# A change to a kernel

A Trainium2 kernel in raw Bass. Each change is traced through the code before it is run; then its result is given, and at the end why.

## The inputs

From the reference program:

~~~python
D_MODEL = 1024
BATCH = 1
SEQ = 512
DEPTH = 2
N_MIXERS = 4
HEAD_DIM = 64
ROPE_THETA = 500000.0
ROT_DIM = HEAD_DIM // 4
Q_BLOCK = 128
A_HEADS = 16
A_KV_HEADS = 4
A_WINDOW = 128
B_HEADS = 16
B_Q_RANK = 384
B_KV_RANK = 256
B_NOPE = 64
B_ROPE = 32
B_V = 64
C_HEADS = 16
C_KV_HEADS = 4
C_CMP_LEN = 32
C_CMP_STRIDE = 16
C_CMP_HIDDEN = 128
C_SEL_LEN = 64
C_N_SEL = 16
C_WINDOW = 512
D_HEADS = 8
D_SUB = 64
M_GROUPS = 4
M_PER_GROUP = 8
M_EXPERTS = M_GROUPS * M_PER_GROUP
M_TOPK = 2
M_HIDDEN = 512
LN_EPS = 1e-5
RMS_EPS = 1e-6
D_MIX = D_MODEL
N_GROUPS = 4
GROUP_WIDTH = D_MIX // N_GROUPS
N_HEADS_GROUP = GROUP_WIDTH // HEAD_DIM
CONF_KERNEL = 31
SHORT_KERNEL = 3
FFN_KERNEL = 3
D_FF = 2816
BLOCK_Q = 128
RET_CHUNK = 128
ROPE_BASE = 10000.0
NORM_EPS = 1e-6
N_IN_SLICES = 12
D_IN = N_IN_SLICES * GROUP_WIDTH
_drawn_inputs = setup_inputs
def setup_inputs(seed=0):
    out = dict(first_inputs(seed))
    for name, value in second_inputs(seed + 1).items():
        if name != "x":
            out[name + "_2"] = value
    return out
def setup_inputs(seed=0):
    import zlib
    import numpy as np
    out = dict(_drawn_inputs(seed))
    spreads = {}
    factors = {'b_q_norm': 7.01, 'b_kv_norm': 3.987, 'conf_dw_b_2': 2.848, 'conf_ln_b_2': 5.999}
    for name, (base, spread) in spreads.items():
        noise = np.random.default_rng([zlib.crc32(name.encode()), seed]).standard_normal(out[name].shape)
        drawn = base * np.exp(spread * noise) if base else spread * noise
        out[name] = jnp.asarray(drawn.astype(out[name].dtype))
    for name, factor in factors.items():
        out[name] = (out[name] * factor).astype(out[name].dtype)
    return out
~~~

## The kernel

This version passes the check below. Parts that the changes do not touch are left out, as marked.

~~~python
import math
from contextlib import ExitStack
import numpy as np
import concourse.bass as bass
from concourse import mybir
F32, BF16, I32, U32 = mybir.dt.float32, mybir.dt.bfloat16, mybir.dt.int32, mybir.dt.uint32
F32R = mybir.dt.float32r
ALU = mybir.AluOpType
ACT = mybir.ActivationFunctionType
AX = mybir.AxisListType
P = 128
SEQ = 512
D = 1024
NT = SEQ // P
ND = D // P
HD = 64
NEG = -1.0e30
DEPTH = 2
ALPHA = (2 * DEPTH) ** 0.25
LN_EPS, RMS_EPS = 1e-5, 1e-6
A_HEADS, A_KV, WINDOW = 16, 4, 128
B_HEADS, B_QR, B_KVR, B_NOPE, B_ROPE, B_V = 16, 384, 256, 64, 32, 64
GROUPS, PER_GROUP, TOPK, HIDDEN = 4, 8, 2, 512
# ... lines 24 to 40 left out
C_ID, C_ONE, C_TRISB, C_TRIRANK, C_BLK, C_RA, C_RB, C_RR = range(0, 1024, 128)
# ... lines 42 to 48 left out
C_END = C_MASKS + P
# ... lines 50 to 60 left out
    for st in starts:
# ... lines 62 to 92 left out
class Stage:
    def __init__(self, nc, name):
        self.nc, self.name, self.ctx, self.sem_ctx, self.sems = nc, name, ExitStack(), ExitStack(), []
    def sem(self, name):
        self.sems.append(self.sem_ctx.enter_context(self.nc.semaphore(f"{self.name}_{name}")))
# ... lines 98 to 111 stand in the diff
class Link:
    def __init__(self, eng, sem):
        self.eng, self.sem, self.n = eng, sem, 0
    def __call__(self, ins):
        self.n += 1
        ins.then_inc(self.sem, 1)
        self.eng.wait_ge(self.sem, self.n)
# ... lines 119 to 123 left out
class Core:
    def __init__(self, nc, a, out):
        self.nc, self.a, self.out, self.stale = nc, a, out, []
        self.resid = nc.alloc_sbuf_tensor("resid", [P, NT, D], F32)
        self.cst = nc.alloc_sbuf_tensor("cst", [P, C_END], F32)
# ... lines 129 to 132 left out
        self.ps = nc.alloc_psum_tensor("ps", [P, 8, 512], F32)
    def attention_buffers(self, st):
        self.hT, self.ring = st.sb("hT", [P, ND, SEQ]), st.sb("ring", [P, 6, 2048])
    def clear_stale(self, eng):
# ... lines 137 to 142 stand in the diff
        self.stale = []
    def const(self, at, n=P):
        return self.cst[:, at:at + n]
    @property
    def ident(self):
# ... lines 148 to 153 left out
    def __init__(self, st, name, shape):
        self.hi, self.lo = st.sb(name + "_hi", shape, F32R), st.sb(name + "_lo", shape, F32R)
# ... lines 156 to 160 left out
    def __init__(self, k, name, at):
        self.nc, self.name, self.at = k.nc, name, at
    def put(self, name, kb, shape, dt=F32):
        end = int(kb * 1024) + math.prod(shape[1:]) * (2 if dt == BF16 else 4)
        assert int(kb * 1024) % 32 == 0 and self.at + end <= self.nc.sbuf_usable_end, (name, self.at + end)
        return self.nc.alloc_sbuf_tensor_at(f"{self.name}_{name}", shape, dt, offset=self.at + int(kb * 1024))
# ... lines 167 to 300 left out
class AfterMix:
    def __init__(self, st, plan, name, gain_kb, small_kb):
        self.gain, self.shift = plan.put(name + "gain", gain_kb, [P, D]), plan.put(name + "shift", gain_kb + 4, [P, D])
        self.stats, self.mv, self.lnv, self.rs, self.eps = plan.row(small_kb, [
            (name + n, shape, F32) for n, shape in (("stats", [P, NT, 2, 6]), ("mv", [P, NT, 2]), ("lnv", [P, NT]), ("rs", [P, NT]), ("eps", [P, 1]))])
        (self.gain_in, self.out_made, self.evacuated, self.counted, self.var_ready, self.logged, self.rooted, self.gained, self.normed) = (
            st.sem(name + n) for n in ("gain_in", "out_made", "evacuated", "counted", "var_ready", "logged", "rooted", "gained", "normed_x"))
    def load_gains(self, k, sp, layer, n):
        sp.dma_start(self.gain[:, :], k.a["ln_g"][layer, n:n + 1, :].to_broadcast([P, D])).then_inc(self.gain_in, 16)
        sp.dma_start(self.shift[:, :], k.a["ln_b"][layer, n:n + 1, :].to_broadcast([P, D])).then_inc(self.gain_in, 16)
    def add(self, k, dve, t, half, bank):
# ... lines 312 to 316 left out
        dve.bn_stats(self.stats[:, t, half, :], part).then_inc(self.counted, 1)
# ... lines 318 to 326 stand in the diff
        act.wait_ge(self.var_ready, t + 1)
        act.activation(self.lnv[:, t:t + 1], self.mv[:, t, 1:2], ACT.Ln, bias=self.eps[:, 0:1]).then_inc(self.logged, 1)
# ... lines 329 to 339 stand in the diff
    def turn(self, k, pe, rt, t):
        pe.wait_ge(self.normed, t + 1)
        if t:
            pe.wait_ge(rt.taken, 2 * t)
        for j in range(ND):
# ... lines 345 to 350 stand in the diff
WIN_UNITS = [(0, 0, 0), (1, 0, 0), (0, 0, 1), (1, 0, 1), (0, 1, 0), (1, 1, 0), (0, 1, 1), (1, 1, 1),
             (2, 0, 0), (2, 0, 1), (2, 1, 0), (2, 1, 1), (3, 0, 0), (3, 0, 1), (3, 1, 0), (3, 1, 1)]
WIN_DONE = [max(u for u, (n, _, _) in enumerate(WIN_UNITS) if n == t) + 1 for t in range(NT)]
def window_layer(k, base, layer, r, weights):
    st = Stage(k.nc, "win")
    plan = Plan(k, "win", base)
    x = plan.split("x", 0, 16, [P, ND, SEQ])
    ring = [plan.split(f"w{n}", 32 + 16 * n, 40 + 16 * n, [P, 2048]) for n in range(3)]
    second_out = plan.split("w_o2", 16, 24, [P, 2048])
    raw = plan.put("raw", 80, [P, 2, 2048])
# ... lines 361 to 368 left out
     expd, normed, turned, turned_kept, mixed, o_hi, o_lo, cleared, chain) = (st.sem(n) for n in (
        "ident_in", "cst_in", "tab_in", "sink_in", "cast", "x_turned", "x_hi", "x_lo", "hi_made", "lo_made", "proj", "v_kept", "bare_kept",
        "rotated", "placed", "scored", "maxed", "expd", "normed", "turned", "turned_kept", "mixed", "o_hi", "o_lo", "cleared", "chain"))
    x_in, loaded = [st.sem(f"x{t}") for t in range(NT)], [st.sem(f"loaded{n}") for n in range(2)]
    a = k.a
    K, V, Q, O = 0, 1, 2, 6
# ... lines 375 to 378 left out
    tile_banks = lambda t: k.ps[:, 2 * t:2 * t + 2, :].rearrange("p b c -> p (b c)")
    by_column = lambda t: tile_banks(t).rearrange("p (j c) -> p j c", j=ND)
    cols = lambda t: slice(t * P, (t + 1) * P)
# ... lines 382 to 444 left out
        def _(pool):
            pool.memset(am.eps[:, :], LN_EPS).then_inc(cleared, 1)
            pool.wait_ge(cleared, 1)
# ... lines 448 to 628 left out
            def split_high(t):
                act.wait_ge(x_turned, t + 1)
                act.activation(x[0][:, :, cols(t)], by_column(t), ACT.Copy).then_inc(x_hi, 1)
            def high(p):
                free = {3: 2, 4: 6, 5: 8, 6: 10, 7: 12, 8: 14, 9: 14}
                if p in free:
                    act.wait_ge(proj, free[p])
                act.wait_ge(loaded[p % 2], loads_of(p))
                act.activation(laid(p, pieces[p][0][:, :]), as_read(p), ACT.Copy).then_inc(hi_made, 1)
# ... lines 638 to 736 left out
            def split_low(t):
                dve.wait_ge(x_hi, t + 1)
                dve.tensor_tensor(x[1][:, :, cols(t)], by_column(t), x[0][:, :, cols(t)].bitcast(F32), ALU.subtract).then_inc(x_lo, 1)
            def low(p):
                dve.wait_ge(hi_made, p + 1)
                hi, lo = pieces[p]
                dve.tensor_tensor(laid(p, lo[:, :]), as_read(p), laid(p, hi[:, :].bitcast(F32)), ALU.subtract).then_inc(lo_made, 1)
# ... lines 744 to 848 left out
class Routes:
    def __init__(self, nc, name):
        self.weight = nc.alloc_sbuf_tensor(f"{name}_weight", [P, TOPK, NT], F32)
        self.take = nc.alloc_sbuf_tensor(f"{name}_take", [P, COLS], I32)
        self.put = nc.alloc_sbuf_tensor(f"{name}_put", [P, COLS], I32)
        self.expert = nc.alloc_sbuf_tensor(f"{name}_expert", [1, COLS], I32)
        self.blocks = nc.alloc_sbuf_tensor(f"{name}_blocks", [1, 1], I32)
        self.rows_in, self.ys_out = nc.alloc_semaphore(f"{name}_rows_in"), nc.alloc_semaphore(f"{name}_ys_out")
        self.x_dram = nc.dram_tensor(f"{name}_x", (SEQ, D), F32, kind="Internal").ap()
        self.y_dram = nc.dram_tensor(f"{name}_y", (SEQ * TOPK * 2, D // 2), F32, kind="Internal").ap()
class ExpertWeights:
    def __init__(self, k, st):
        self.k = k
        more = st.sb("weights", [P, WEIGHT_SETS - 1, 6, 2048])
        sets = [k.ring[:, :, :]] + [more[:, s] for s in range(WEIGHT_SETS - 1)]
        self.gate_up = [[w[:, 2 * m:2 * m + 2, :].rearrange("p s (j c) -> p (s j) c", c=HIDDEN) for m in range(2)] for w in sets]
        self.down = [w[:, 4:6, :].rearrange("p s (j c) -> p (s j) c", c=D) for w in sets]
        self.loaded = [[st.sem(f"loaded{s}_{c}") for c in range(6)] for s in range(WEIGHT_SETS)]
        self.used = [[st.sem(f"used{s}_{c}") for c in range(6)] for s in range(WEIGHT_SETS)]
    def load(self, sp, layer, s, e, before, chunks=range(6)):
# ... lines 869 to 883 left out
        for sems in self.loaded + self.used:
# ... lines 885 to 894 left out
def experts(k, layer, r, weights):
    st = Stage(k.nc, f"moe{layer}")
    xs, xsT = st.sb("xs", [SLOTS, D]), st.sb("xsT", [P, ND, SLOTS])
    silu, hid, hidT, ys = st.sb("silu", [P, 256]), st.sb("hid", [P, 256]), st.sb("hidT", [P, 2, P]), st.sb("ys", [P, 512])
    take, put = st.sb("take", [SLOTS, 1], I32), st.sb("put", [P, 1], I32)
    (take_set, put_set, rows_turned, xsT_kept, silued, hid_kept, hid_turned, hidT_kept, ys_kept, tick_sp, tick_pool, tick_pe, cleared, grown) = (
        st.sem(n) for n in ("take_set", "put_set", "rows_turned", "xsT_kept", "silued", "hid_kept", "hid_turned", "hidT_kept",
                            "ys_kept", "tick_sp", "tick_pool", "tick_pe", "cleared", "grown"))
    rows_in, ys_out = r.rows_in, r.ys_out
    row_of_tile = xs[:, :].rearrange("s (c p j) -> s c j p", c=2, j=4)
    hid_of_tile = hid[:, :].rearrange("s (p j) -> s j p", j=2)
    loaded, used = weights.loaded, weights.used
    count = dict(min_val=1, max_val=MAX_BLOCKS - EXPERTS + 1)
    with k.nc.Block() as block:
# ... lines 909 to 999 left out
        def _(dve):
# ... lines 1001 to 1016 left out
# ... lines 1017 to 1078 stand in the diff
    plan = Plan(k, "lat", base)
# ... lines 1080 to 1086 stand in the diff
    c_q, c_kv = plan.split("c_q", 32, 38, [P, 3, SEQ]), plan.split("c_kv", 74, 172, [P, 2, SEQ])
# ... lines 1088 to 1095 left out
    cm = AfterMix(st, plan, "c", 170, 180.75)
# ... lines 1097 to 1109 stand in the diff
    cuts = (0, 256, 512, B_QR + B_KVR + B_ROPE)
# ... lines 1111 to 1114 left out
    tile_banks = lambda t: k.ps[:, 2 * t:2 * t + 2, :].rearrange("p b c -> p (b c)")
    by_column = lambda t: tile_banks(t).rearrange("p (j c) -> p j c", j=ND)
    cols = lambda t: slice(t * P, (t + 1) * P)
    units = LAT_UNITS
    scale = (B_NOPE + B_ROPE) ** -0.5
# ... lines 1120 to 1132 left out
    whole = lambda p, low: (downs[p] if p < UQ else outs[p - O])[low][:, 0:size(p)]
# ... lines 1134 to 1144 left out
    with k.nc.Block() as block:
        @block.sync
        def _(sp):
            def load(p):
# ... lines 1149 to 1154 left out
                elif p < UKV:
                    src = a["b_w_uq"][0, (p - UQ) * P:(p - UQ + 1) * P, :]
                elif p < O:
                    src = a["b_w_ukv"][0, (p - UKV) * P:(p - UKV + 1) * P, :]
                else:
# ... lines 1160 to 1177 stand in the diff
                sp.dma_start(gains[:, 3:5], a["b_kv_norm"][0].rearrange("(j p) -> p j", p=P)).then_inc(small_in, 16)
            rt.load_router(k, sp, layer)
# ... lines 1180 to 1201 left out
        def _(pool):
            pool.memset(cm.eps[:, :], LN_EPS).then_inc(cleared, 1)
            pool.memset(rms_eps[:, :], RMS_EPS).then_inc(cleared, 1)
            pool.memset(am.eps[:, :], LN_EPS).then_inc(cleared, 1)
            k.clear_stale(pool)
# ... lines 1207 to 1212 stand in the diff
                pe.wait_ge(cm.normed, t + 1)
# ... lines 1214 to 1301 left out
            def out_part(t, e):
# ... lines 1303 to 1312 left out
                for j in range(2 * (e % 4), 2 * (e % 4) + 2):
                    if t == 0 and half == 0 and j % 2 == 0:
                        pe.wait_ge(lo_made, done_of(O + j // 2))
                    ins = split_matmul(pe, k.ps[:, out_bank(t, half), :], [y[:, j, cols(t % 2)] for y in o],
# ... lines 1317 to 1324 stand in the diff
            down_tile(1, slice(0, 2 * P))
# ... lines 1326 to 1381 left out
        def _(act):
            def split_high(t):
                act.wait_ge(x_turned, t + 1)
# ... lines 1385 to 1391 stand in the diff
                    act.wait_ge(kr_made, 4)
# ... lines 1393 to 1451 left out
            def out_high(u):
                n, g = units[u]
                act.wait_ge(mixed, u + 1)
                if n >= 2:
# ... lines 1456 to 1471 stand in the diff
# ... lines 1472 to 1522 left out
# ... lines 1523 to 1535 stand in the diff
            def low(p):
                dve.wait_ge(hi_made, done_of(p))
                src = raw[:, p % 2, 0:size(p)]
                if split(p):
                    for lo, hi, one in zip(stores(p, 1), stores(p, 0), parts(p, src)):
                        dve.tensor_tensor(lo, one, hi.bitcast(F32), ALU.subtract).then_inc(lo_made, 1)
                else:
                    dve.tensor_tensor(whole(p, 1), src, whole(p, 0).bitcast(F32), ALU.subtract).then_inc(lo_made, 1)
# ... lines 1544 to 1578 left out
            def out_low(u):
                n, g = units[u]
# ... lines 1581 to 1600 stand in the diff
            dve.wait_ge(small_in, 32)
# ... lines 1602 to 1657 left out
# ... lines 1658 to 1665 stand in the diff
        (self.proj, self.kept, self.zeroed, self.tables_in, self.decay_in, self.scored, self.z_kept, self.z_exp, self.ln_done, self.sp_done,
# ... lines 1667 to 1672 left out
# ... lines 1673 to 1681 stand in the diff
    plan = Plan(k, "l", k.nc.sbuf_base)
# ... lines 1683 to 1704 left out
    out_gains = [plan.put(f"out_gain{n}", 36 + 4 * n, [P, D]) for n in range(2)]
    end_gains = [plan.put(f"end_gain{n}", 24 + 4 * n, [P, D]) for n in range(2)]
# ... lines 1707 to 1712 stand in the diff
    ring += [tuple(y[:, :] for y in x) for x in outs] + in_w
    ring += [ring[AT_OUT], tuple(y[:, :] for y in second_up)] + [in_w[n % 2] for n in range(2, 2 * STEPS)]
    ring += [(in_w + in_h)[d % 4] for d in range(STEPS - 1)] + [tuple(y[:, :] for y in last_down)]
    views = lambda n, j: [x.rearrange("p (j c) -> p j c", j=j) for x in ring[n]]
    loaded, hi_made, lo_made = [st.sem(f"loaded{n}") for n in range(2)], st.sem("hi_made"), st.sem("lo_made")
    rows_in, par_turned, par_kept, first_gain, end_gain_in, chain, stored, cleared = (
        st.sem(n) for n in ("rows_in", "par_turned", "par_kept", "first_gain", "end_gain_in", "chain", "stored", "cleared"))
    sig = [Signals(st, l) for l in range(DEPTH)]
    opening = Rounds(st, "open", False, True)
# ... lines 1722 to 1724 left out
    index_of = lambda g: order_of_rounds.index(g)
    before_layer = lambda l: ending[l - 1] if l else opening
    n_par = (88, 74, 62)
    a = k.a
    tile_banks = lambda t: k.ps[:, 2 * t:2 * t + 2, :].rearrange("p b c -> p (b c)")
# ... lines 1730 to 1743 left out
    with k.nc.Block() as block:
        @block.sync
        def _(sp):
            def load(l, n):
                m = PIECES * l + n
                src, j = source(l, n)
                if m >= 2:
                    sp.wait_ge(lo_made, m - 1)
                sp.dma_start(raw[:, m % 2, :].rearrange("p (j c) -> p j c", j=j), src).then_inc(loaded[m % 2], 16)
# ... lines 1753 to 1767 left out
            for l in range(DEPTH):
                x = sig[l]
                for n in range(2 if l == 0 else 0, PIECES):
# ... lines 1771 to 1776 stand in the diff
# ... lines 1777 to 1783 left out
            for t in range(NT):
                sp.wait_ge(ending[-1].added, t + 1)
                sp.dma_start(k.out[0, t * P:(t + 1) * P, :], k.resid[:, t, :]).then_inc(stored, 16)
            sp.wait_ge(stored, 16 * NT)
# ... lines 1788 to 1794 stand in the diff
# ... lines 1795 to 1799 left out
        def _(pe):
            def turn(g, t):
                pe.wait_ge(g.scaled, t + 1)
                for j in range(ND):
                    ins = pe.transpose(k.ps[:, 2 * t + j // 4, (j % 4) * P:(j % 4 + 1) * P], xn_of(g)[t % 2][:, j * P:(j + 1) * P], k.ident)
                ins.then_inc(g.turned, 1)
# ... lines 1806 to 1818 left out
            def up_unit(l, i, q, cols):
                whi, wlo = views(AT_UP + 2 * i + q // 2, ND)
                m = q % 2
                for j in range(ND):
# ... lines 1823 to 1836 stand in the diff
            def mixer(l):
                x = sig[l]
                def project(u):
                    s, i = UNITS[u]
                    if i == 0:
                        ready(l, s)
                    if u >= 8:
                        pe.wait_ge(x.kept, u - 7 if u < 10 else u - 1)
                    unit(l, u).then_inc(x.proj, 1)
# ... lines 1846 to 1915 left out
                def ret_mix(p):
                    pe.wait_ge(x.ret_done, 8 * p + 8)
                    pe.wait_ge(x.kept, DONE[RV])
# ... lines 1919 to 1925 stand in the diff
                project(10)
# ... lines 1927 to 2010 left out
            def feed_forward(l):
# ... lines 2012 to 2047 left out
                for t in range(NT):
# ... lines 2049 to 2065 stand in the diff
        @block.scalar
        def _(act):
            def high(l, n):
# ... lines 2069 to 2095 left out
                elif l:
                    act.wait_ge(sig[l - 1].down_used, 4 + 2 * n)
                m = PIECES * l + n
# ... lines 2099 to 2118 stand in the diff
                act.wait_ge(g.turned, t + 1)
                act.activation(tile_cols(h.hi, t), by_column(t), ACT.Copy).then_inc(g.h_hi, 1)
            def finish_all(g, made):
# ... lines 2122 to 2129 left out
            def mixer(l):
# ... lines 2131 to 2159 left out
                def inverse_root(dst, src, stat, scale, rsd):
                    act.wait_ge(x.stat, stat)
                    act.activation(dst, src, ACT.Ln, scale=scale, bias=eps[:, 0:1]).then_inc(x.logs, 1)
                    act.wait_ge(x.logs, rsd)
# ... lines 2164 to 2169 stand in the diff
                    keep(2 + i, glu[:, i, CONF_K - 1:])
# ... lines 2171 to 2249 left out
            def feed_forward(l):
                x = sig[l]
                for i in range(STEPS):
# ... lines 2253 to 2265 left out
                    for m in range(2):
                        act.wait_ge(x.product, 2 * i + m + 1)
# ... lines 2268 to 2290 stand in the diff
                high(l, AT_UP)
# ... lines 2292 to 2302 left out
        def _(dve):
            link = Link(dve, chain)
            def low(l, n):
                m = PIECES * l + n
                hi, lo = ring[n]
                dve.wait_ge(hi_made, m + 1)
# ... lines 2309 to 2316 stand in the diff
                r, xn = index_of(g), xn_of(g)[t % 2]
                if g.mix:
# ... lines 2319 to 2325 left out
            def split_low(g, t):
                dve.wait_ge(g.h_hi, t + 1)
                dve.tensor_tensor(tile_cols(h.lo, t), by_column(t), tile_cols(h.hi, t).bitcast(F32), ALU.subtract).then_inc(g.h_lo, 1)
# ... lines 2329 to 2337 left out
            def mixer(l):
# ... lines 2339 to 2373 left out
                def low_of_y(n, dst, src, hi):
                    dve.wait_ge(x.y_high, n + 1)
                    dve.tensor_tensor(dst, src, hi.bitcast(F32), ALU.subtract).then_inc(x.y_low, 1)
# ... lines 2377 to 2382 stand in the diff
                low(l, 4)
# ... lines 2384 to 2414 left out
                decayed(0, 2)
                low(l, 10)
# ... lines 2417 to 2424 stand in the diff
                dve.sem_inc(x.conv_done, 1)
# ... lines 2426 to 2458 left out
            def feed_forward(l):
                x = sig[l]
                for i in range(STEPS):
# ... lines 2462 to 2474 left out
                    for m in range(2):
                        dve.wait_ge(x.act_hi, 2 * i + m + 1)
# ... lines 2477 to 2487 stand in the diff
                low(l, AT_UP + 1)
                dve.wait_ge(sig[l].gains_in, 32)
# ... lines 2490 to 2502 left out
def program(nc, a, out):
    k = Core(nc, a, out)
    routes = [Routes(nc, f"r{layer}") for layer in range(DEPTH)]
# ... lines 2506 to 2509 left out
    window_layer(k, base, 0, routes[0], weights)
    experts(k, 0, routes[0], weights)
# ... lines 2512 to 2519 stand in the diff
# ... lines 2520 to 2533 left out
~~~

## The check

Each version is built for the chip and then run in the instruction-level simulator with its race detector on. The run must end, and the outputs must be finite and agree with the reference within bounds. A version can fail by a data race, a semaphore race, a deadlock, NaN or inf, wrong values, a read of memory that it has not written, or a refusal by the build. The simulator fills memory that was never written with NaN and refuses most reads of bytes that still belong to an earlier tile.

## Change 1, to the kernel above

~~~diff
--- before.py
+++ after.py
@@ -98,14 +98,6 @@
         return self.sems[-1]
     def sb(self, name, shape, dt=F32):
         return self.ctx.enter_context(self.nc.sbuf_tensor(f"{self.name}_{name}", shape, dt))
-    def close(self):
-        with self.nc.Block() as block:
-            @block.gpsimd
-            def _(pool):
-                for s in self.sems:
-                    pool.sem_clear(s)
-        self.ctx.close()
-        self.sem_ctx.close()
     def retire(self, k):
         self.ctx.close()
         k.stale.append(self)
@@ -137,6 +129,26 @@
         for st in self.stale:
             for s in st.sems:
                 eng.sem_clear(s)
+    def sweep(self, loads):
+        sems = [s for st in self.stale for s in st.sems]
+        third = -(-len(sems) // 3)
+        with self.nc.Block() as block:
+            @block.sync
+            def _(sp):
+                loads(sp)
+            @block.gpsimd
+            def _(pool):
+                for s in sems[:third]:
+                    pool.sem_clear(s)
+            @block.vector
+            def _(dve):
+                for s in sems[third:2 * third]:
+                    dve.sem_clear(s)
+            @block.scalar
+            def _(act):
+                for s in sems[2 * third:]:
+                    act.sem_clear(s)
+        self.free_stale()
     def free_stale(self):
         for st in self.stale:
             st.sem_ctx.close()
@@ -318,9 +330,9 @@
         if half:
             dve.wait_ge(self.counted, n + 1)
             dve.bn_aggr(self.mv[:, t, :], self.stats[:, t, :, :]).then_inc(self.var_ready, 1)
-    def stats_of(self, k, dve, t):
+    def stats_of_sum(self, k, dve, t):
         for half in range(2):
-            dve.bn_stats(self.stats[:, t, half, :], k.resid[:, t, half * 512:(half + 1) * 512]).then_inc(self.counted, 1)
+            dve.bn_stats(self.stats[:, t, half, :], k.ps[:, 2 * t + half, :]).then_inc(self.counted, 1)
         dve.wait_ge(self.counted, 2 * t + 2)
         dve.bn_aggr(self.mv[:, t, :], self.stats[:, t, :, :]).then_inc(self.var_ready, 1)
     def root(self, act, t):
@@ -329,11 +341,15 @@
         act.wait_ge(self.logged, t + 1)
         act.activation(self.rs[:, t:t + 1], self.lnv[:, t:t + 1], ACT.Exp, scale=-0.5).then_inc(self.rooted, 1)
     def norm(self, k, dve, t):
-        x = k.resid[:, t, :]
+        self.centre(k, dve, t, k.resid[:, t, :])
+        self.finish(k, dve, t)
+    def centre(self, k, dve, t, src):
         if t == 0:
             dve.wait_ge(self.gain_in, 32)
         dve.wait_ge(self.var_ready, t + 1)
-        dve.scalar_tensor_tensor(x, x, self.mv[:, t, 0:1], self.gain[:, :], ALU.subtract, ALU.mult).then_inc(self.gained, 1)
+        dve.scalar_tensor_tensor(k.resid[:, t, :], src, self.mv[:, t, 0:1], self.gain[:, :], ALU.subtract, ALU.mult).then_inc(self.gained, 1)
+    def finish(self, k, dve, t):
+        x = k.resid[:, t, :]
         dve.wait_ge(self.rooted, t + 1)
         dve.wait_ge(self.gained, t + 1)
         dve.scalar_tensor_tensor(x, x, self.rs[:, t:t + 1], self.shift[:, :], ALU.mult, ALU.add).then_inc(self.normed, 1)
@@ -345,6 +361,32 @@
             ins = pe.transpose(k.ps[:, 4 + j // 4, (j % 4) * P:(j % 4 + 1) * P], k.resid[:, t, j * P:(j + 1) * P], k.ident)
             if j % 4 == 3:
                 ins.then_inc(rt.turned, 1)
+class Collect:
+    def __init__(self, st, plan, rows_kb, diag_kb, before):
+        self.before = before
+        self.rows = [plan.put(f"rows{t}", kb, [P, TOPK, D]) for t, kb in enumerate(rows_kb)]
+        self.diag = plan.put("diag", diag_kb, [P, TOPK, NT, P])
+        self.y_in = [st.sem(f"y{t}") for t in range(NT)]
+        self.spread, self.collected = st.sem("spread"), st.sem("collected")
+    def load(self, sp, t):
+        src = self.before.y_dram.rearrange("(c t p h) d -> t p c (h d)", c=TOPK, p=P, h=2)[t]
+        sp.dma_start(self.rows[t][:, :, :], src).then_inc(self.y_in[t], 16)
+    def diagonals(self, k, act):
+        for t in range(NT):
+            for c in range(TOPK):
+                ins = act.activation(self.diag[:, c, t, :], k.ident, ACT.Copy, scale=self.before.weight[:, c, t:t + 1])
+        ins.then_inc(self.spread, 1)
+    def own(self, k, pe):
+        for t in range(NT):
+            for half in range(2):
+                pe.matmul(k.ps[:, 2 * t + half, :], k.ident, k.resid[:, t, half * 512:(half + 1) * 512], start=True, stop=False)
+    def add(self, k, pe, t):
+        pe.wait_ge(self.spread, 1)
+        pe.wait_ge(self.y_in[t], 16)
+        for half in range(2):
+            for c in range(TOPK):
+                ins = pe.matmul(k.ps[:, 2 * t + half, :], self.diag[:, c, t, :], self.rows[t][:, c, half * 512:(half + 1) * 512], start=False, stop=c == TOPK - 1)
+        ins.then_inc(self.collected, 1)
 def take_turned(k, copy, eng, rt, t, half):
     eng.wait_ge(rt.turned, 2 * t + half + 1)
     copy(rt.hT[:, 4 * half:4 * half + 4, t * P:(t + 1) * P], k.ps[:, 4 + half, :].rearrange("p (j c) -> p j c", j=4)).then_inc(rt.taken, 1)
@@ -1017,62 +1059,6 @@
             for_each_block(dve, n, body)
     k.free_stale()
     st.retire(k)
-def combine(k, layer, r):
-    st = Stage(k.nc, f"comb{layer}")
-    gain, shift, warm = st.sb("gain", [P, D]), st.sb("shift", [P, D]), st.sb("warm", [P, 1])
-    stats, mv, sd, rs = st.sb("stats", [P, NT, 2, 6]), st.sb("mv", [P, NT, 2]), st.sb("sd", [P, NT]), st.sb("rs", [P, NT])
-    y_in = [st.sem(f"y{i}") for i in range(NT)]
-    gain_in, var_ready, sd_ready, summed, counted, gained, shifted, chain = (
-        st.sem(n) for n in ("gain_in", "var", "sd", "summed", "counted", "gained", "shifted", "chain"))
-    rows = k.ring[:, 0:4, :].rearrange("p s (c d) -> p s c d", c=2)
-    y_rows = r.y_dram.rearrange("(c t p h) d -> t p c (h d)", c=TOPK, p=P, h=2)
-    with k.nc.Block() as block:
-        @block.sync
-        def _(sp):
-            for t in range(NT):
-                sp.dma_start(rows[:, t], y_rows[t]).then_inc(y_in[t], 16)
-                if t == 0:
-                    sp.dma_start(gain[:, :], k.a["ln_g"][layer, 1:2, :].to_broadcast([P, D])).then_inc(gain_in, 16)
-                    sp.dma_start(shift[:, :], k.a["ln_b"][layer, 1:2, :].to_broadcast([P, D])).then_inc(gain_in, 16)
-        @block.gpsimd
-        def _(pool):
-            k.clear_stale(pool)
-        @block.vector
-        def _(dve):
-            link = Link(dve, chain)
-            def weigh(t):
-                x = k.resid[:, t, :]
-                dve.wait_ge(y_in[t], 16)
-                link(dve.scalar_tensor_tensor(x, rows[:, t, 0, :], r.weight[:, 0, t:t + 1], x, ALU.mult, ALU.add))
-                dve.scalar_tensor_tensor(x, rows[:, t, 1, :], r.weight[:, 1, t:t + 1], x, ALU.mult, ALU.add).then_inc(summed, 1)
-                dve.wait_ge(summed, t + 1)
-                for h in range(2):
-                    dve.bn_stats(stats[:, t, h, :], x[:, h * 512:(h + 1) * 512]).then_inc(counted, 1)
-                dve.wait_ge(counted, 2 * t + 2)
-                link(dve.bn_aggr(mv[:, t, :], stats[:, t, :, :]))
-                dve.tensor_scalar(sd[:, t:t + 1], mv[:, t, 1:2], LN_EPS, None, ALU.add).then_inc(var_ready, 1)
-            def finish(t):
-                x = k.resid[:, t, :]
-                dve.wait_ge(sd_ready, t + 1)
-                dve.scalar_tensor_tensor(x, x, mv[:, t, 0:1], gain[:, :], ALU.subtract, ALU.mult).then_inc(gained, 1)
-                link(dve.reciprocal(rs[:, t:t + 1], sd[:, t:t + 1]))
-                dve.wait_ge(gained, t + 1)
-                dve.scalar_tensor_tensor(x, x, rs[:, t:t + 1], shift[:, :], ALU.mult, ALU.add).then_inc(shifted, 1)
-            weigh(0)
-            dve.wait_ge(gain_in, 32)
-            for t in range(NT):
-                if t + 1 < NT:
-                    weigh(t + 1)
-                finish(t)
-            dve.wait_ge(shifted, NT)
-        @block.scalar
-        def _(act):
-            act.activation(warm[:, :], k.cst[:, C_ONE:C_ONE + 1], ACT.Sqrt)
-            for t in range(NT):
-                act.wait_ge(var_ready, t + 1)
-                act.activation(sd[:, t:t + 1], sd[:, t:t + 1], ACT.Sqrt).then_inc(sd_ready, 1)
-    k.free_stale()
-    st.close()
 LAT_UNITS = [(n, g) for n in range(NT) for g in range(4)]
 def latent_layer(k, base, layer, before, r, weights):
     st = Stage(k.nc, "lat")
@@ -1080,7 +1066,7 @@
     x = plan.split("x", 0, 16, [P, ND, SEQ])
     downs = [plan.split("d0", 32, 40, [P, 2048]), plan.split("d1", 48, 56, [P, 2048]), plan.split("d2", 64, 69, [P, 1280])]
     raw = plan.put("raw", 80, [P, 2, 2048])
-    rows = plan.put("rows", 112, [P, NT, TOPK, D])
+    cl = Collect(st, plan, (112, 120, 128, 136), 96, before)
     uq = [plan.split("u0", 112, 118, [P, 1536]), plan.split("u1", 124, 130, [P, 1536]), plan.split("u2", 136, 154, [P, 1536])]
     uk, uv = plan.split("uk", 0, 8, [P, 2, D]), plan.split("uv", 48, 56, [P, 2, D])
     c_raw = plan.put("c_raw", 160, [P, 6, SEQ])
@@ -1097,13 +1083,13 @@
     am = AfterMix(st, plan, "m", 170, 181.25)
     rt = Routing(st, plan, hT, 160, 164, 168, 178.5, 174.375)
     gains, nm, sm, rd, rms_eps = plan.row(180.25, [("gains", [P, 5], F32), ("nm", [P, 4], F32), ("sm", [P, 4], F32), ("rd", [P, 4], F32), ("rms_eps", [P, 1], F32)])
-    (tab_in, small_in, fresh, cleared, weighed, hi_made, lo_made, x_turned, x_hi, x_lo, down, c_kept, squared, summed, logged, rooted, scaled, c_hi, c_lo,
+    (tab_in, small_in, fresh, cleared, hi_made, lo_made, x_turned, x_hi, x_lo, down, c_kept, squared, summed, logged, rooted, scaled, c_hi, c_lo,
      up, bare_kept, rotated, placed, kr_made, q_kept, k_kept, v_kept, scored, maxed, expd, normed, turned, turned_kept, mixed, o_hi, o_lo, chain) = (
         st.sem(n) for n in (
-            "tab_in", "small_in", "fresh", "cleared", "weighed", "hi_made", "lo_made", "x_turned", "x_hi", "x_lo", "down", "c_kept", "squared", "summed",
+            "tab_in", "small_in", "fresh", "cleared", "hi_made", "lo_made", "x_turned", "x_hi", "x_lo", "down", "c_kept", "squared", "summed",
             "logged", "rooted", "scaled", "c_hi", "c_lo", "up", "bare_kept", "rotated", "placed", "kr_made", "q_kept", "k_kept", "v_kept", "scored",
             "maxed", "expd", "normed", "turned", "turned_kept", "mixed", "o_hi", "o_lo", "chain"))
-    y_in, loaded = [st.sem(f"y{t}") for t in range(NT)], [st.sem(f"loaded{n}") for n in range(2)]
+    loaded = [st.sem(f"loaded{n}") for n in range(2)]
     a = k.a
     DOWN, UQ, UKV, O = 0, 3, 6, 8
     size = lambda p: (2048, 2048, 1280, 1536, 1536, 1536, 2048, 2048, 2048, 2048, 2048, 2048)[p]
@@ -1160,18 +1146,15 @@
                     src = a["b_w_o"][0, (p - O) * 2 * P:(p - O + 1) * 2 * P, :].rearrange("(j p) c -> p j c", p=P)
                     dst = dst.rearrange("p (j c) -> p j c", j=2)
                 sp.dma_start(dst, src).then_inc(loaded[p % 2], 16)
-            def y_tile(t):
-                y_rows = before.y_dram.rearrange("(c t p h) d -> t p c (h d)", c=TOPK, p=P, h=2)
-                sp.dma_start(rows[:, t], y_rows[t]).then_inc(y_in[t], 16)
             def keep_rows(t):
                 sp.wait_ge(am.normed, t + 1)
                 sp.dma_start(r.x_dram[t * P:(t + 1) * P, :], k.resid[:, t, :]).then_inc(rt.x_out, 16)
-            y_tile(0)
+            cl.load(sp, 0)
             cm.load_gains(k, sp, layer - 1, 1)
-            y_tile(1)
+            cl.load(sp, 1)
             load(0)
-            y_tile(2)
-            y_tile(3)
+            cl.load(sp, 2)
+            cl.load(sp, 3)
             load(1)
             with k.nc.allow_non_contiguous_dma(reason="640 gains, one to a partition"):
                 sp.dma_start(gains[:, 0:3], a["b_q_norm"][0].rearrange("(j p) -> p j", p=P)).then_inc(small_in, 16)
@@ -1207,6 +1190,9 @@
             weights.clear(pool)
             pool.sem_inc(fresh, 1)
             pool.wait_ge(cleared, 3)
+            for p in range(2):
+                pool.wait_ge(hi_made, p + 1)
+                pool.tensor_tensor(whole(p, 1), raw[:, p, :], whole(p, 0).bitcast(F32), ALU.subtract).then_inc(lo_made, 1)
         @block.tensor
         def _(pe):
             def turn_x(t):
@@ -1317,8 +1303,13 @@
                                        [y[:, (j % 2) * D + half * 512:(j % 2) * D + (half + 1) * 512] for y in outs[j // 2]], j == 0, j == ND - 1)
                 if e % 4 == 3:
                     ins.then_inc(am.out_made, 1)
+            cl.own(k, pe)
+            cl.add(k, pe, 0)
+            cl.add(k, pe, 1)
             turn_x(0)
+            cl.add(k, pe, 2)
             turn_x(1)
+            cl.add(k, pe, 3)
             pe.wait_ge(x_lo, 2)
             down_tile(0, slice(0, 2 * P))
             turn_x(2)
@@ -1385,7 +1376,7 @@
                 act.activation(x[0][:, :, cols(t)], by_column(t), ACT.Copy).then_inc(x_hi, 1)
             def high(p):
                 if p in (UQ, UQ + 1, UQ + 2):
-                    act.wait_ge(weighed, NT)
+                    act.wait_ge(cl.collected, NT)
                 elif p == UKV:
                     act.wait_ge(down, 6)
                 elif p in (O, O + 1):
@@ -1456,16 +1447,17 @@
                     act.wait_ge(am.out_made, 2 * (n - 1))
                 act.activation(o[0][:, 2 * g:2 * g + 2, cols(n % 2)], k.ps[:, 6, 0:2 * P].rearrange("p (i q) -> p i q", i=2), ACT.Copy).then_inc(o_hi, 1)
             act.preload_act_table_set("natural_log_exp_and_others")
+            cl.diagonals(k, act)
             act.wait_ge(cleared, 3)
             cm.root(act, 0)
             high(0)
             cm.root(act, 1)
             split_high(0)
+            high(1)
+            split_high(1)
             cm.root(act, 2)
-            split_high(1)
-            high(1)
+            split_high(2)
             cm.root(act, 3)
-            split_high(2)
             split_high(3)
             high(2)
             high(3)
@@ -1523,13 +1515,9 @@
         @block.vector
         def _(dve):
             link = Link(dve, chain)
-            def weigh(t):
-                y = k.resid[:, t, :]
-                dve.wait_ge(y_in[t], 16)
-                link(dve.scalar_tensor_tensor(y, rows[:, t, 0, :], before.weight[:, 0, t:t + 1], y, ALU.mult, ALU.add))
-                dve.scalar_tensor_tensor(y, rows[:, t, 1, :], before.weight[:, 1, t:t + 1], y, ALU.mult, ALU.add).then_inc(weighed, 1)
-                dve.wait_ge(weighed, t + 1)
-                cm.stats_of(k, dve, t)
+            def stats(t):
+                dve.wait_ge(cl.collected, t + 1)
+                cm.stats_of_sum(k, dve, t)
             def split_low(t):
                 dve.wait_ge(x_hi, t + 1)
                 dve.tensor_tensor(x[1][:, :, cols(t)], by_column(t), x[0][:, :, cols(t)].bitcast(F32), ALU.subtract).then_inc(x_lo, 1)
@@ -1581,20 +1569,23 @@
                 dve.wait_ge(o_hi, u + 1)
                 at = o[1][:, 2 * g:2 * g + 2, cols(n % 2)], o[0][:, 2 * g:2 * g + 2, cols(n % 2)].bitcast(F32)
                 dve.tensor_tensor(at[0], k.ps[:, 6, 0:2 * P].rearrange("p (i q) -> p i q", i=2), at[1], ALU.subtract).then_inc(o_lo, 1)
-            weigh(0)
-            weigh(1)
-            cm.norm(k, dve, 0)
-            weigh(2)
-            cm.norm(k, dve, 1)
-            low(0)
+            stats(0)
+            cm.centre(k, dve, 0, tile_banks(0))
+            cm.finish(k, dve, 0)
+            stats(1)
+            cm.centre(k, dve, 1, tile_banks(1))
+            cm.finish(k, dve, 1)
             split_low(0)
-            weigh(3)
-            cm.norm(k, dve, 2)
+            stats(2)
+            cm.centre(k, dve, 2, tile_banks(2))
             split_low(1)
-            cm.norm(k, dve, 3)
-            low(1)
+            cm.finish(k, dve, 2)
+            stats(3)
+            cm.centre(k, dve, 3, tile_banks(3))
             split_low(2)
+            cm.finish(k, dve, 3)
             split_low(3)
+            dve.wait_ge(lo_made, 2)
             low(2)
             low(3)
             low(4)
@@ -1658,8 +1649,8 @@
 class Rounds:
     def __init__(self, st, name, mix, norm):
         self.mix, self.norm = mix, norm
-        self.squared, self.biased, self.rooted, self.added, self.scaled, self.turned, self.h_hi, self.h_lo = (
-            st.sem(f"{name}_{n}") for n in ("squared", "biased", "rooted", "added", "scaled", "turned", "h_hi", "h_lo"))
+        self.squared, self.rooted, self.added, self.scaled, self.turned, self.h_hi, self.h_lo = (
+            st.sem(f"{name}_{n}") for n in ("squared", "rooted", "added", "scaled", "turned", "h_hi", "h_lo"))
         self.step = mix + norm
 class Signals:
     def __init__(self, st, l):
@@ -1673,9 +1664,9 @@
         (self.gains_in, self.first_out, self.out_made, self.up_made, self.evacuated, self.convolved, self.silued, self.product, self.act_hi,
          self.act_lo, self.down_used, self.down_made) = (st.sem(f"{n}{l}") for n in (
             "gains_in", "first_out", "out_made", "up_made", "evacuated", "convolved", "silued", "product", "act_hi", "act_lo", "down_used", "down_made"))
-def second_block(k):
+def second_block(k, before):
     st = Stage(k.nc, "l")
-    par, eps = st.sb("par", [P, DEPTH, 3, P]), st.sb("eps", [P, 1])
+    par, eps, ln_eps = st.sb("par", [P, DEPTH, 3, P]), st.sb("eps", [P, 1]), st.sb("ln_eps", [P, 1])
     ss, sd, rs = (st.sb(n, [P, 5, 2, NT]) for n in ("ss", "sd", "rs"))
     h, w = Split(st, "h", [P, ND, SEQ]), Split(st, "w", [P, 2, 2048])
     raw = st.sb("raw", [P, 2, 2048])
@@ -1707,6 +1698,14 @@
     out_xn = [plan.put("out_xn0", 32, [P, D]), plan.put("out_xn1", 92.3125, [P, D])]
     end_xn = [plan.put(f"end_xn{n}", 90.5 + 4 * n, [P, D]) for n in range(2)]
     rows = plan.put("rows", 32, [P, DEPTH, 3, P])
+    cl = Collect(st, plan, (36, 44, 68, 76), 24, before)
+    cm = AfterMix(st, plan, "c", 0, 84)
+    def first_loads(sp):
+        cl.load(sp, 0)
+        cm.load_gains(k, sp, DEPTH - 1, 1)
+        for t in range(1, NT):
+            cl.load(sp, t)
+    k.sweep(first_loads)
     in_w = [(w.hi[:, n, :], w.lo[:, n, :]) for n in range(2)]
     in_h = [tuple(y[:, 4 * n:4 * n + 4, :].rearrange("p a s -> p (a s)") for y in (h.hi, h.lo)) for n in range(2)]
     ring = [tuple(y[:, :] for y in x) for x in first] + [in_w[n % 2] for n in range(2, N_SLICES)]
@@ -1771,6 +1770,7 @@
                     load(l, n)
                     if n == 3:
                         sp.wait_ge(x.proj, DONE[CONV])
+                        sp.wait_ge(par_turned, DEPTH)
                         sp.dma_start(tables[:, :, :], a["k_roper"]).then_inc(x.tables_in, 16)
                         sp.dma_start(decay[:, :, :], a["k_decay"]).then_inc(x.decay_in, 16)
                     if n == AT_OUT:
@@ -1788,7 +1788,12 @@
         @block.gpsimd
         def _(pool):
             pool.memset(eps[:, :], RMS_EPS).then_inc(cleared, 1)
-            pool.wait_ge(cleared, 1)
+            pool.memset(ln_eps[:, :], LN_EPS).then_inc(cleared, 1)
+            pool.wait_ge(cleared, 2)
+            for n in range(2):
+                hi, lo = ring[n]
+                pool.wait_ge(hi_made, n + 1)
+                pool.tensor_tensor(lo, raw[:, n, :], hi.bitcast(F32), ALU.subtract).then_inc(lo_made, 1)
             for l in range(DEPTH):
                 zeroed = sig[l].zeroed
                 pool.wait_ge(sig[l].proj, DONE[CONV])
@@ -1823,14 +1828,14 @@
                     ins = split_matmul(pe, k.ps[:, up_bank(i, q), cols], [x[:, j, m * P:(m + 1) * P] for x in (whi, wlo)],
                                        (h.hi[:, j, cols], h.lo[:, j, cols]), j == 0, j == ND - 1)
                 return ins
-            def in_halves(l, g, one, piece, made):
+            def in_halves(l, g, one, piece, made, turns=((), (), (3,), ())):
                 pe.wait_ge(g.h_lo, 2)
                 for q in range(4):
                     if q % 2 == 0:
                         ready(l, piece + q // 2)
                     one(q, slice(0, 2 * P))
-                    if q == 2:
-                        turn(g, 3)
+                    for t in turns[q]:
+                        turn(g, t)
                 pe.wait_ge(g.h_lo, NT)
                 for q in range(4):
                     one(q, slice(2 * P, SEQ)).then_inc(made, 1)
@@ -1919,7 +1924,10 @@
                     if p:
                         pe.wait_ge(x.ro_kept, 1)
                     pair_mix(p, 7, wr[2 * p:2 * p + 2], 1, x.ret_mixed)
-                for u in range(4, 9):
+                project(4)
+                project(5)
+                pe.wait_ge(par_kept, DEPTH)
+                for u in range(6, 9):
                     project(u)
                 sb_first(0)
                 project(9)
@@ -2049,17 +2057,21 @@
                     rest(t)
                     if l + 1 < DEPTH and t:
                         turn(ending[l], t - 1)
-            pe.wait_ge(rows_in, DEPTH * 11 * 16)
-            for l in range(DEPTH):
-                for s in range(3):
-                    ins = pe.transpose(k.ps[:, 6 + l, s * P:s * P + n_par[s]], rows[0:n_par[s], l, s, :], k.cst[0:n_par[s], C_ID:C_ID + n_par[s]])
-                ins.then_inc(par_turned, 1)
+            def turn_parameters():
+                pe.wait_ge(rows_in, DEPTH * 11 * 16)
+                for l in range(DEPTH):
+                    for s in range(3):
+                        ins = pe.transpose(k.ps[:, 6 + l, s * P:s * P + n_par[s]], rows[0:n_par[s], l, s, :], k.cst[0:n_par[s], C_ID:C_ID + n_par[s]])
+                    ins.then_inc(par_turned, 1)
+            cl.own(k, pe)
+            for t in range(NT):
+                cl.add(k, pe, t)
             turn(opening, 0)
             turn(opening, 1)
-            turn(opening, 2)
-            pe.wait_ge(par_kept, 2)
             for l in range(DEPTH):
-                in_halves(l, before_layer(l), lambda q, cols: unit(l, q, cols), 0, sig[l].proj)
+                in_halves(l, before_layer(l), lambda q, cols: unit(l, q, cols), 0, sig[l].proj, *([((), (2,), (), (3,))] if l == 0 else []))
+                if l == 0:
+                    turn_parameters()
                 mixer(l)
                 project_out(l)
                 feed_forward(l)
@@ -2099,20 +2111,19 @@
                 act.wait_ge(loaded[m % 2], 16 * (m // 2 + 1))
                 act.activation(ring[n][0], raw[:, m % 2, :], ACT.Copy).then_inc(hi_made, 1)
             def root(g, n, t):
-                v = g.step * t + n + 1
-                act.wait_ge(g.biased, v)
-                act.activation(sd[:, index_of(g), n, t:t + 1], sd[:, index_of(g), n, t:t + 1], ACT.Sqrt).then_inc(g.rooted, 1)
+                r, v = index_of(g), g.step * t + n + 1
+                act.wait_ge(g.squared, v)
+                act.activation(sd[:, r, n, t:t + 1], ss[:, r, n, t:t + 1], ACT.Sqrt, scale=1.0 / D, bias=eps[:, 0:1]).then_inc(g.rooted, 1)
             def finish(g, t, made):
                 junk, r = xn_of(g)[t % 2], index_of(g)
-                if t >= 2 and g.norm:
-                    act.wait_ge(g.turned, t - 1)
+                if t >= 2:
+                    act.wait_ge(g.turned if g.norm else g.added, t - 1)
                 if g.mix:
                     act.wait_ge(made, t + 1)
                     act.activation(junk[:, :], tile_banks(t), ACT.Square, accum_out=ss[:, r, 0, t:t + 1]).then_inc(g.squared, 1)
                     root(g, 0, t)
                 if g.norm:
-                    if g.mix:
-                        act.wait_ge(g.added, t + 1)
+                    act.wait_ge(g.added if g.mix else cm.normed, t + 1)
                     act.activation(junk[:, :], k.resid[:, t, :], ACT.Square, accum_out=ss[:, r, g.mix, t:t + 1]).then_inc(g.squared, 1)
                     root(g, int(g.mix), t)
             def split_high(g, t):
@@ -2164,6 +2175,8 @@
                     act.activation(dst, dst, ACT.Exp, scale=-0.5).then_inc(x.rsd, 1)
                 high(l, 2)
                 high(l, 3)
+                if l == 0:
+                    keep_parameters()
                 for i in range(2):
                     keep(i, gate[:, i, :], ACT.Sigmoid)
                 for i in range(2):
@@ -2268,23 +2281,31 @@
                         act.activation(act_t[0][:, 2 * i + m, :], conv_of(m), ACT.Copy).then_inc(x.act_hi, 1)
                 for d in range(2, STEPS):
                     high(l, AT_DOWN + d)
+            def keep_parameters():
+                for l in range(DEPTH):
+                    act.wait_ge(par_turned, l + 1)
+                    for s in range(3):
+                        ins = act.activation(par[:, l, s, 0:n_par[s]], k.ps[:, 6 + l, s * P:s * P + n_par[s]], ACT.Copy)
+                    ins.then_inc(par_kept, 1)
+            def deviation(t):
+                act.wait_ge(cm.var_ready, t + 1)
+                act.activation(cm.lnv[:, t:t + 1], cm.mv[:, t, 1:2], ACT.Sqrt, bias=ln_eps[:, 0:1]).then_inc(cm.logged, 1)
+            cl.diagonals(k, act)
+            act.wait_ge(cleared, 2)
+            deviation(0)
+            finish(opening, 0, None)
+            deviation(1)
+            split_high(opening, 0)
+            finish(opening, 1, None)
             high(0, 0)
+            deviation(2)
+            split_high(opening, 1)
             high(0, 1)
-            finish(opening, 0, None)
-            finish(opening, 1, None)
-            for l in range(DEPTH):
-                act.wait_ge(par_turned, l + 1)
-                for s in range(3):
-                    ins = act.activation(par[:, l, s, 0:n_par[s]], k.ps[:, 6 + l, s * P:s * P + n_par[s]], ACT.Copy)
-                ins.then_inc(par_kept, 1)
-            split_high(opening, 0)
             finish(opening, 2, None)
-            split_high(opening, 1)
+            deviation(3)
+            split_high(opening, 2)
             finish(opening, 3, None)
-            split_high(opening, 2)
             split_high(opening, 3)
-            act.wait_ge(par_kept, DEPTH)
-            act.wait_ge(cleared, 1)
             for l in range(DEPTH):
                 x = sig[l]
                 mixer(l)
@@ -2309,8 +2330,6 @@
                 dve.tensor_tensor(lo, raw[:, m % 2, :], hi.bitcast(F32), ALU.subtract).then_inc(lo_made, 1)
             def inverse_root(g, n, t):
                 v, r = g.step * t + n + 1, index_of(g)
-                dve.wait_ge(g.squared, v)
-                dve.tensor_scalar(sd[:, r, n, t:t + 1], ss[:, r, n, t:t + 1], 1.0 / D, RMS_EPS, ALU.mult, ALU.add).then_inc(g.biased, 1)
                 dve.wait_ge(g.rooted, v)
                 link(dve.reciprocal(rs[:, r, n, t:t + 1], sd[:, r, n, t:t + 1]))
             def finish(g, t):
@@ -2377,6 +2396,7 @@
                 low(l, 2)
                 low(l, 3)
                 dve.wait_ge(x.kept, 4)
+                dve.wait_ge(par_kept, DEPTH)
                 dve.wait_ge(x.zeroed, 2)
                 link(dve.tensor_tensor(glu[:, :, CONF_K - 1:], glu[:, :, CONF_K - 1:], gate[:, :, :], ALU.mult))
                 taps(8)
@@ -2417,8 +2437,8 @@
                 taps(6)
                 decayed(1, 0)
                 decayed(1, 1)
+                decayed(1, 2)
                 low(l, 11)
-                decayed(1, 2)
                 taps(8)
                 assert done_taps[0] == len(TAPS)
                 dve.wait_ge(x.tapped, len(TAPS))
@@ -2477,11 +2497,32 @@
                         dve.tensor_tensor(act_t[1][:, 2 * i + m, :], conv_of(m), act_t[0][:, 2 * i + m, :].bitcast(F32), ALU.subtract).then_inc(x.act_lo, 1)
                 for d in range(2, STEPS):
                     low(l, AT_DOWN + d)
-            low(0, 0)
-            low(0, 1)
+            def stats(t):
+                dve.wait_ge(cl.collected, t + 1)
+                cm.stats_of_sum(k, dve, t)
+                cm.centre(k, dve, t, tile_banks(t))
+            def normed(t):
+                dve.wait_ge(cm.logged, t + 1)
+                dve.reciprocal(cm.rs[:, t:t + 1], cm.lnv[:, t:t + 1]).then_inc(cm.rooted, 1)
+                cm.finish(k, dve, t)
+            stats(0)
+            normed(0)
+            stats(1)
             dve.wait_ge(first_gain, 16)
-            finish_all(opening)
-            dve.wait_ge(par_kept, DEPTH)
+            finish(opening, 0)
+            normed(1)
+            split_low(opening, 0)
+            stats(2)
+            finish(opening, 1)
+            split_low(opening, 1)
+            normed(2)
+            stats(3)
+            finish(opening, 2)
+            split_low(opening, 2)
+            normed(3)
+            finish(opening, 3)
+            split_low(opening, 3)
+            dve.wait_ge(lo_made, 2)
             for l in range(DEPTH):
                 mixer(l)
                 low(l, AT_UP)
@@ -2512,8 +2553,7 @@
     latent_layer(k, base, 1, routes[0], routes[1], weights)
     experts(k, 1, routes[1], weights)
     first.retire(k)
-    combine(k, 1, routes[1])
-    second_block(k)
+    second_block(k, routes[1])
 INPUTS = ["x", "a_w_in", "a_sinks", "a_w_o", "b_w_down", "b_q_norm", "b_kv_norm", "b_w_uq", "b_w_ukv", "b_w_o",
           "moe_w_group", "moe_w_expert", "moe_w_gate", "moe_w_up", "moe_w_down", "ln_g", "ln_b",
           "norm_mix_pre_2", "norm_mix_post_2", "norm_ffn_pre_2", "norm_ffn_post_2", "w_in_2", "conf_dw_w_2", "conf_dw_b_2",
~~~

### Trace

1. Hunks in order.
- `Stage.close` and `combine` go; `Core.sweep` comes in: clears on three engines plus loads.
- `AfterMix`: `stats_of_sum` reads PSUM banks 2t and 2t+1; `norm` splits into `centre` and `finish`.
- `Collect`: rows 8 KiB each, `diag` 4 KiB, six semaphores, matmuls into banks 2t+half.
- Latent layer: residual sum moves to PE, low parts 0 and 1 to GpSimd, orders change.
- Second block: `ln_eps`, collect and final LayerNorm in front, parameter transposes moved, `biased` dropped, `low(l, 11)` later.

2. The sum itself. `own` issues eight matmuls with `start=True`, one per bank, covering 512 fp32 columns, which is exactly 2 KiB. `add` continues with `start=False`. The Trainium skill's PSUM page says a first matmul clears the bits of its own bank only, so `turn_x(0)` in banks 0 and 1 between `add(1)` and `add(2)` cannot upset banks 4 and 5. The diagonal is symmetric, so `diag.T @ rows` scales row p by its weight. The values are right.

3. Does `centre` overwrite `k.resid[:, t]` before `own` reads it? DVE waits `cl.collected >= t+1`; that increment sits on a matmul issued after all eight `own` matmuls, and the TensorE page states that matmuls complete in program order. Ordered.

4. Is the bank overwritten before DVE has read it? `turn_x(t)` starts with `pe.wait_ge(cm.normed, t + 1)`, and `finish` waits `gained`, which `centre` raises after reading `tile_banks(t)`. Bank reuse is covered. `centre` has one PSUM tensor and one SBUF tensor, legal on VectorE.

5. Latent first trips. ACT: `root(0)`, `high(0)`, `root(1)`, `split_high(0)`, `high(1)`, `split_high(1)`. DVE: stats, centre, finish for 0 and 1, then `split_low(0)`. PE: adds 0 and 1, `turn_x(0)` at normed 1, add 2, `turn_x(1)` at normed 2, add 3, then x_lo 2. `split_low(1)` needs x_hi 2, which needs x_turned 2, which needs normed 2, already given. No cycle.

6. Latent last trips. DVE `finish(2)` needs `rooted` 3 from `root(2)`, which needs var_ready 3: present. PE `down_tile(0)` needs low parts from GpSimd, which need only `hi_made` 1. Then `turn_x(2)` at normed 3 feeds `split_high(2)`, `split_low(2)`; `root(3)` follows with var_ready 4 already raised; `finish(3)` follows. The chain ends.

7. Two writers of `lo_made`: can a wait be met by the wrong one? GpSimd raises 1 and 2, each behind `hi_made` p+1. DVE has `dve.wait_ge(lo_made, 2)` before `low(2)`; the second block has the same line before its mixers. The counts are unambiguous. GpSimd operands are all SBUF, `raw` and the split tiles.

8. `rows` at 112 to 144 KiB is overwritten by the `uq` splits; `high` for those pieces waits `cl.collected, NT`, after the last read. `diag` takes 96 to 100 KiB; the owner of that range lies in left-out lines, so nothing is claimed.

9. Sweep. The removed `combine` held the clear and free of the stale semaphores. `sweep` cuts the same list at third and 2*third, so each is cleared once, in a block after `experts` ends; `free_stale` follows the block. `cl` and `cm` take their 15 semaphores before the free, so none coincides with one being cleared. Later semaphores of the stage are made after it. Loads in flight across the block's end are met by `y_in` and `gain_in` waits.

10. Second-block plan: `cm` gains 0 to 8, `diag` 24 to 28, rows 36 to 52 and 68 to 84, small row at 84; parameter `rows` 32 to 35. These are disjoint. `out_gains` (36 to 44) and `end_gains` (24 to 32) overlap them, but their loads and the place of `first` are left out. `ln_eps` adds one small tile; the total cannot be formed.

11. Second-block schedule. ACT `deviation(0)` gives logged 1; DVE `normed(0)`, `stats(1)`; ACT `finish(opening, 0)` waits cm.normed 1, then roots; DVE scales; PE turns 0. `normed(1)` needs `deviation(1)`, which follows `finish(opening, 0)` on ACT and needs var_ready 2 from `stats(1)`: present. `split_low(0)` gets x of `split_high(0)`. Middle: `finish(opening, 2)` on ACT waits turned 1 and normed 3; DVE gives normed 3 after logged 3, before it waits rooted 3. `split_low(2)` needs PE's `turn(2)`, after units q = 0, 1, which need h_lo 2 and `lo_made` 1 from GpSimd. Last: `deviation(3)` precedes `split_high(2)`, `finish(opening, 3)` gives rooted 4, and `turn(3)` follows q = 3. It closes.

12. Is `biased` missed? `root` now waits `g.squared`, reads `ss` with scale 1/D and bias `eps`; ACT waited `cleared, 2` first. DVE waits `rooted` and takes the reciprocal: the same value. `finish` for rounds without norm gains a wait on `added` t-1, which guards the junk buffer.

13. Parameters. PE writes banks 6 and 7 after `pe.wait_ge(g.h_lo, NT)`, so tile 3's transposes are consumed. `project(4)` and `project(5)` precede the wait on `par_kept`; the `kept` wait at u >= 8 suggests bank u mod 8 up to unit 9, so units 6 and 7 follow it. ACT copies after `high(l, 3)`, DVE waits `par_kept` before taps. `tables` may cover parameter rows: SP waits `par_turned, DEPTH`. GpSimd, formerly behind PE's old wait, keeps five unseen lines after `zeroed`; undecided.

14. `low(l, 11)` after `decayed(1, 2)`: a cycle would follow if PE wanted slice 11 before scoring that chunk. The scoring order is left out; no printed line makes it so.

15. Weighing. No certain fault appears in the printed lines. The riskiest new access is the write of `centre` over `k.resid` beside PE's reads, closed by `dve.wait_ge(cl.collected, t + 1)`. Residual risk lies in unseen placements at 96 KiB and in the moved `low(l, 11)`. The forecast is a pass.

Verdict before the run: it passes the check (chance of passing: 73 in 100).

### Result

The version passed the check. It also gave the right result on a Trainium2 chip.

## Why change 1 passed

A near version failed with a data race:

~~~text
RaceCondition: Single-core race (core 0)
WRITE(l_decay_7121) without proper synchronization with prior op READ(l_rows_7167) which is PE instruction #5747, but this WRITE is only synchronized with PE instructions through #5744. The current op is SDMA packets on HWDGE queue of SP (qSPDynamicHW) engines 0,1,2,3,4,5,6,7,8,9,10,11,12,13,14,15 (#481 on engine 0).
Prior Instruction I-7794 :  PE Matmult out=[dt.float32@ps_set+3328:[[4096, 128], [1, 62]]] in=[dt.float32@cst_set:[[1623, 62], [1, 62]], dt.float32@l_rows_7167_set+256:[[768, 62], [1, 128]]] start_tensor_calc=True stop_tensor_calc=True is_transpose=True tile_size=(64, 128) tile_position=(0, 0)  update:S[l_par_turned]++1
[cut]
~~~

From that version to this one:

~~~diff
--- before.py
+++ after.py
@@ -1771,4 +1771,5 @@
                     if n == 3:
                         sp.wait_ge(x.proj, DONE[CONV])
+                        sp.wait_ge(par_turned, DEPTH)
                         sp.dma_start(tables[:, :, :], a["k_roper"]).then_inc(x.tables_in, 16)
                         sp.dma_start(decay[:, :, :], a["k_decay"]).then_inc(x.decay_in, 16)
@@ -2116,6 +2117,6 @@
             def finish(g, t, made):
                 junk, r = xn_of(g)[t % 2], index_of(g)
-                if t >= 2 and g.norm:
-                    act.wait_ge(g.turned, t - 1)
+                if t >= 2:
+                    act.wait_ge(g.turned if g.norm else g.added, t - 1)
                 if g.mix:
                     act.wait_ge(made, t + 1)
~~~

The likeliest break is the reuse of the parameter `rows` bytes. Earlier, PE transposed `rows` and waited `par_kept, 2` before `in_halves`, so any `x.proj` count implied that those reads were over. The change runs `turn_parameters()` after layer 0's `in_halves`, so `sp.wait_ge(x.proj, DONE[CONV])` no longer implies it.

The near version lacks the added SP wait; it also lacks the ACT wait on `g.added` in `finish`, which the message does not concern. Its message names the `l_decay` DMA write against PE #5747 reading `l_rows`, with synchronization only through #5744. The operand offsets fit: PSUM 3328 is bank 6 (3072) plus 256, and `l_rows`+256 is l = 0, s = 2, read over 62 partitions, which is `n_par[2]`. #5747 is therefore layer 0's third transpose, and #5744 is likely the last `in_halves` matmul, the one that carries `proj`.

In this version `sp.wait_ge(par_turned, DEPTH)` stands before both the `tables` and `decay` loads. Each layer's last transpose carries one increment, so 2 means all six reads are done; the Trainium skill's TensorE page has matmuls completing in program order. The deciding rule, from code and message: a DMA that reuses bytes must be ordered after their last reader, here by a wait on the semaphore that the last read raises. That `decay` overlaps `rows` comes from the message; its placement is not printed. The simulator and the chip both passed.

The trace in hindsight. The forecast was right. Step 13 decided it with "SP waits `par_turned, DEPTH`", though it named `tables` as the possible overlap, where the message shows `decay`; step 15 ranked another access as the riskiest.

Step 6 is false twice. "`root(3)` follows with var_ready 4 already raised": `stats(3)` is issued after `finish(2)`, and nothing orders it before ACT reaches `root(3)`; it merely needs nothing from `root(3)`. "need only `hi_made` 1": `pool.wait_ge(cleared, 3)` also stands before. Neither makes a cycle.

Step 13's bank u mod 8 is a guess, and its five unseen GpSimd lines are at most four, since the last of lines 1795 to 1799 must be the decorator of `def _(pe)`; steps 8, 10, 13 and 14 met left-out lines. For this run, the pass settles the 96 KiB placement, the moved `low(l, 11)` and the GpSimd lines.

To carry over. When a change moves a buffer's last reads later in one engine's order, check every wait that stood for those reads, above all the one before a DMA that reuses the bytes; it needs a semaphore raised by the last read itself or by something that can only come after it, as `x.proj` did before this change.
